# A change to a kernel

A Trainium2 kernel in Tile for eight cores. Each change is traced through the code before it is run; then its result is given, and at the end why.

## The inputs

From the reference program:

~~~python
D_MODEL = 1024
BATCH = 1
SEQ = 256
DEPTH = 1
GRID_W = 64
CTX_LEN = 256
RET_HEADS = 8
RET_QK_DIM = 128
RET_V_DIM = 256
RET_QK = RET_HEADS * RET_QK_DIM
RET_V = RET_HEADS * RET_V_DIM
RET_CHUNK = 128
ROPE_BASE = 10000.0
CONV_DIM = D_MODEL
CONV_WIDTH = 31
N_BRANCHES = 2
N_GROUPS = 4
EXPERTS_PER_GROUP = 8
N_EXPERTS = N_GROUPS * EXPERTS_PER_GROUP
EXPERT_TOP_K = 2
EXPERT_FF = 512
LN_EPS = 1e-5
ALPHA = (2.0 * DEPTH) ** 0.25
BETA = (8.0 * DEPTH) ** -0.25
Q_OFF = 0
K_OFF = Q_OFF + RET_QK
V_OFF = K_OFF + RET_QK
G_OFF = V_OFF + RET_V
GLU_OFF = G_OFF + RET_V
GATE_OFF = GLU_OFF + 2 * CONV_DIM
IN_COLS = GATE_OFF + N_BRANCHES * D_MODEL
kernel_name = 'hybrid_retention_conformer_hmoe_block'
~~~

The reference program's inputs, by name, type and shape, before any split over the cores:

~~~text
x: bfloat16 [1, 256, 1024]
c: bfloat16 [1, 1024]
ctx: bfloat16 [1, 256, 1024]
c_ctx: bfloat16 [1024]
w_ada: bfloat16 [1, 1024, 6144]
b_ada: bfloat16 [1, 6144]
w_in: bfloat16 [1, 1024, 10240]
b_in: bfloat16 [1, 10240]
ret_decay_fwd: bfloat16 [1, 8]
ret_decay_bwd: bfloat16 [1, 8]
w_ret_out: bfloat16 [1, 2048, 1024]
conv_dw: bfloat16 [1, 31, 1024]
conv_dw_b: bfloat16 [1, 1024]
conv_ln_g: bfloat16 [1, 1024]
conv_ln_b: bfloat16 [1, 1024]
w_conv_out: bfloat16 [1, 1024, 1024]
b_conv_out: bfloat16 [1, 1024]
w_mix_out: bfloat16 [1, 1024, 1024]
b_mix_out: bfloat16 [1, 1024]
ln1_g: bfloat16 [1, 1024]
ln1_b: bfloat16 [1, 1024]
w_router_grp: bfloat16 [1, 1024, 4]
b_router_grp: bfloat16 [1, 4]
w_router_exp: bfloat16 [1, 1024, 32]
b_router_exp: bfloat16 [1, 32]
w_exp_gate: bfloat16 [1, 32, 1024, 512]
w_exp_up: bfloat16 [1, 32, 1024, 512]
w_exp_down: bfloat16 [1, 32, 512, 1024]
ln2_g: bfloat16 [1, 1024]
ln2_b: bfloat16 [1, 1024]
~~~

## The kernel

This version passes the check below. Parts that the changes do not touch are left out, as marked.

~~~python
import math
import numpy as np
import ml_dtypes
import concourse.bass as bass
from concourse import mybir
BF = mybir.dt.bfloat16
F32 = mybir.dt.float32
I32 = mybir.dt.int32
AF = mybir.ActivationFunctionType
OP = mybir.AluOpType
AX = mybir.AxisListType
GROUPS = [list(range(8))]
ALPHA = 2.0 ** 0.25
EPS = 1e-5
CAP = 64
XC = 32
GATE = (1, 3, 3, 2)
CHUNKS = ((0, 512), (512, 256), (768, 256))
CORES = ("core_a", "core_b", "hbm")
def input_shard_spec():
    return {
        "w_exp_gate": (None, CORES, None, None),
# ... lines 23 to 35 left out
def _rope_tables():
    t = np.arange(256)
    r = (t // 64).astype(np.float32)
    col = (t % 64).astype(np.float32)
    inv = (10000.0 ** (-np.arange(32, dtype=np.float32) / 32)).astype(np.float32)
    ang = np.concatenate([r[:, None] * inv, col[:, None] * inv], axis=-1)
    ang = np.concatenate([ang, ang], axis=-1)
    cs = np.stack([np.cos(ang).T, np.sin(ang).T], axis=1)
    return np.ascontiguousarray(cs.astype(ml_dtypes.bfloat16))
def kernel(tc, ins, outs):
    nc = tc.nc
    V, S, T, G, SP = nc.vector, nc.scalar, nc.tensor, nc.gpsimd, nc.sync
# ... lines 48 to 50 left out
    with (
        tc.tile_pool(name="sb", bufs=1) as sb,
        tc.tile_pool(name="ps", bufs=1, space=bass.MemoryType.PSUM) as psp,
    ):
# ... lines 55 to 60 left out
        def st(shape, dt, name):
            return sb.tile(shape, dt, name=name, tag=shared.get(name, name))
        turn = [0, 7]
        def ps(shape=None, dt=F32, name="acc"):
            tag = f"acc{turn[0] % turn[1]}"
            turn[0] += 1
            return psp.tile(shape or [128, 512], dt, name=name, tag=tag, bufs=1)
        bulk = []
        gate = [None]
        def big(out_, in_, depth=3):
            d = SP.dma_start(out=out_, in_=in_)
            if len(bulk) >= depth:
                tc.add_manual_dep(d.ins, bulk[-depth].ins.name, sync_dep, reason="limit queued bytes")
            if gate[0] is not None:
                tc.add_manual_dep(d.ins, gate[0].ins.name, sync_dep, reason="queue behind an exchange")
                gate[0] = None
            bulk.append(d)
            return d
# ... lines 79 to 95 left out
        ):
            def xchg(k, dst, pieces, **kw):
                inc = 0
                for d, s in pieces:
                    inc += cc.remote_dma_broadcast_einops(d, s, remote_sem=cc.sems[k], **kw)
                cc.wait_inc(cc.sems[k], inc, acquire=[dst])
# ... lines 102 to 173 left out
            V.memset(lg[:, 6:7], lnscale)
            id_b = st([128, 128], BF, "id_b")
            V.tensor_scalar(id_b[:], iof[:, 0:128], pf[:], None, op0=OP.is_equal)
            id_f = st([128, 128], F32, "id_f")
            V.tensor_scalar(id_f[:], iof[:, 0:128], pf[:], None, op0=OP.is_equal)
# ... lines 179 to 198 left out
            def heat(n):
                p_w = ps()
                for _ in range(n):
                    T.matmul(p_w[:], warm[:, 0:128], warm[:], start=True, stop=True)
# ... lines 203 to 205 left out
            def tr_in(src, p_ts, tt):
                for k in range(8):
                    r_ = T.transpose(p_ts[k // 4][:, k % 4, 128 * tt:128 * tt + 128], src[:, tt, 128 * k:128 * k + 128], id_b[:])
                return r_
            p_xt = [ps([128, 4, 256], BF, "tr") for _ in range(2)]
            tr_in(x_sb, p_xt, 0)
            heat(2)
# ... lines 213 to 222 left out
            tr_in(x_sb, p_xt, 1)
            p_br = ps([128, 64], BF, "tr")
            T.transpose(p_br[:, 0:16], bar[:], id_b[0:16, 0:16])
            T.transpose(p_br[:, 16:26], bcr[:], id_b[0:10, 0:10])
            V.tensor_copy(x_t[:, 0:4, :], p_xt[0][:])
            S.copy(x_t[:, 4:8, :], p_xt[1][:])
            brt = st([128, 26], F32, "brt")
            V.tensor_copy(brt[:], p_br[:, 0:26])
# ... lines 231 to 269 left out
            def small(n):
                for o_, i_ in smalls[:n]:
                    SP.dma_start(out=o_, in_=i_)
                del smalls[:n]
# ... lines 274 to 281 left out
            def load(count):
                for key in todo[:count]:
                    if len(key) == 3:
# ... lines 285 to 287 left out
                        dd[e, kk] = sb.tile([128, 4, 512], BF, name=t_, tag=homes.get(key, t_))
                        big(dd[e, kk][:], ins[nm][0, e].rearrange("(k p) c -> p k c", p=128)[:, 4 * kk:4 * kk + 4, :])
                    else:
# ... lines 291 to 293 left out
                        w_ed[key] = sb.tile([128, 4, wd], BF, name=t_, tag=early[e] if n == 0 else shared[t_])
# ... lines 295 to 305 left out
            def bias4(t_, lo):
                return t_[:, lo:lo + 8].rearrange("p (r m) -> p m r", m=2).unsqueeze(3).to_broadcast([128, 2, 4, 2])
# ... lines 308 to 311 left out
            def modul(dst, src, k, c, act):
                r = 2 * (k // 2) + c
                sc, sh = mt[:, k % 2, 8 + r:9 + r], mt[:, k % 2, r:r + 1]
                if act:
                    S.activation(dst[:, k, :], src[:, k, :], AF.Identity, scale=sc, bias=sh)
                else:
                    V.tensor_scalar(dst[:, k, :], src[:, k, :], sc, sh, op0=OP.mult, op1=OP.add)
# ... lines 319 to 330 left out
            def proj_t(dst, w, act):
                for k in range(8):
                    T.matmul(dst, w[:, k, :], act[:, k, :], start=(k == 0), stop=(k == 7))
            def proj(dst, w, b, act, tt):
                for k in range(8):
                    T.matmul(dst, act[:, k, 128 * tt:128 * tt + 128], w[:, k, :], start=(k == 0), stop=False)
                T.matmul(dst, top[:], brow[:, b, :], start=False, stop=True)
            p_zb = ps()
            proj_t(p_zb[:, 0:256], w_zb, u_t)
            p_cr = ps([128, 64], BF, "tr")
            T.transpose(p_cr[:, 0:32], crow[:], id_b[0:32, 0:32])
            p_d = ps()
            T.matmul(p_d[:, 0:2], ones_b[0:1, 0:128], dec[0:1, :], start=True, stop=True)
# ... lines 344 to 352 left out
            for cb in range(4):
                for a in range(4):
                    T.matmul(p_ws[32 * a:32 * a + 32, 8 * cb:8 * cb + 8], id_b[:, 32 * cb:32 * cb + 32],
                             w_tap[:].rearrange("p (t a) -> p t a", a=4)[:, :, a], start=True, stop=True, tile_position=(0, 32 * a))
            V.tensor_scalar(zsig[:], zsig[:], 0.5, 0.5, op0=OP.mult, op1=OP.add)
# ... lines 358 to 373 left out
            for cb in range(4):
                p_zs = ps()
                for a in range(4):
                    T.matmul(p_zs[32 * a:32 * a + 32, 0:284], id_b[:, 32 * cb:32 * cb + 32], zp[:, a:a + 284], start=True, stop=True,
                             tile_position=(0, 32 * a))
                if cb % 2 == 0:
                    V.tensor_copy(z_st[cb][:], p_zs[:, 0:284])
                else:
                    S.copy(z_st[cb][:], p_zs[:, 0:284])
            p_k = ps()
            proj_t(p_k[:, 0:256], w_k, u_t)
# ... lines 385 to 400 left out
            for t in range(8):
                for cb in range(4):
                    T.matmul(p_cv[32 * cb:32 * cb + 32, 0:256], dgs[:, 8 * cb + t, :], z_st[cb][:, 4 * t:4 * t + 256],
                             start=(t == 0), stop=(t == 7), tile_position=(0, 32 * cb))
            p_ct = [ps([128, 4, 256], BF, "tr") for _ in range(2)]
            for tt in range(2):
                tr_in(c_sb, p_ct, tt)
            p_rot = ps()
            T.matmul(p_rot[:], rot_m[:], qk[:].rearrange("p a t -> p (a t)"), start=True, stop=True)
            p_cb = ps([128, 64], BF, "tr")
            T.transpose(p_cb[:, 0:4], crw[:], id_b[0:4, 0:4])
            ccol = st([128, 4], F32, "ccol")
            V.tensor_copy(ccol[:], p_cb[:, 0:4])
# ... lines 414 to 417 left out
            V.tensor_copy(c_t[:, 0:4, :], p_ct[0][:])
            S.copy(c_t[:, 4:8, :], p_ct[1][:])
            p_v = ps()
            proj(p_v[:, 0:256], w_v, 0, u_t, 0)
            p_st = ps()
            for n, z_ in enumerate((zc, zq)):
                for tt in range(2):
                    T.matmul(p_st[:, 2 * n + tt:2 * n + tt + 1], z_[:, 128 * tt:128 * tt + 128], ones_b[:, 0:1], start=True, stop=True)
            p_zt = ps([128, 2, 128], BF, "tr")
            for tt in range(2):
                T.transpose(p_zt[:, tt, :], zc[:, 128 * tt:128 * tt + 128], id_b[:])
            m_s = st([128, 4], F32, "m_st")
            V.tensor_copy(m_s[:], p_st[:, 0:4])
# ... lines 431 to 480 left out
            for tt in range(2):
                V.tensor_scalar(zn[:, tt, :], p_zt[:, tt, :], rs4[:, tt:tt + 1], zr[:, tt:tt + 1], op0=OP.subtract, op1=OP.mult)
            p_zu = ps([128, 2, 128], BF, "tr")
            for tt in range(2):
                T.transpose(p_zu[:, tt, :], zn[:, tt, :], id_b[:])
            V.tensor_tensor(s_c[:], p_s2[:].rearrange("p (a t) -> p a t", a=2), cmat[:], op=OP.mult)
            zs = st([128, 256], BF, "zs")
# ... lines 488 to 521 left out
            def y_out(dst, it, hf, lhs, w_, scale):
                p_y = ps()
                for n, l_ in enumerate(lhs):
                    T.matmul(p_y[:], l_, w_[n], start=(n == 0), stop=(n == len(lhs) - 1))
                o_ap, p_yv = dst[:, 4 * hf:4 * hf + 4, it, :], p_y[:].rearrange("p (s c) -> p s c", s=4)
                if hf == 0:
                    return V.tensor_copy(o_ap, p_yv) if scale is None else V.tensor_scalar(o_ap, p_yv, scale, None, op0=OP.mult)
                return S.copy(o_ap, p_yv) if scale is None else S.activation(o_ap, p_yv, AF.Copy, scale=scale)
            for it in range(2):
                for hf in range(2):
# ... lines 532 to 541 left out
            T.matmul(p_b[0:32, :], top[:, 0:32], bada[:], start=False, stop=True, tile_position=(0, 0))
            p_rt = ps([128, 2, 2, 128], BF, "tr")
            for it in range(2):
                for vt in range(2):
                    T.transpose(p_rt[:, vt, it, :], ret[:, it, 128 * vt:128 * vt + 128], id_b[:])
            S.copy(ret_t[:], p_rt[:].rearrange("p v i t -> p v (i t)"))
            gab = st([128, 2, 256], F32, "gab")
            p_gt = ps()
# ... lines 550 to 569 left out
            def col_sum(r_t, h):
                p_ys[h] = ps()
                for rr in range(8):
                    T.matmul(p_ys[h][:, 0:128], r_t[:, rr, 128 * h:128 * h + 128], id_b[:], start=(rr == 0), stop=(rr == 7))
            vb = st([128, 5, 256], F32, "vb")
            for n in range(5):
                p_q = ps()
                T.matmul(p_q[:, 0:256], sel_b[:], vrow[:, n, :], start=True, stop=True)
                S.copy(vb[:, n, :], p_q[:, 0:256])
            p_x = ps()
            for j in range(4):
                T.matmul(p_x[32 * j:32 * j + 32, 0:256], id_b[0:32, 0:32], x32[:, 256 * j:256 * j + 256], start=True, stop=True,
                         tile_position=(0, 32 * j))
            xb = st([128, 256], F32, "xb")
# ... lines 584 to 599 left out
            for h in range(2):
                for hf in range(2):
                    p_e = ps()
                    T.matmul(p_e[:], mgt[:, 128 * h:128 * h + 128], w_mx[:, 512 * hf:512 * hf + 512], start=True, stop=True)
                    if hf == 0:
                        V.tensor_copy(mxs[:, h, 512 * hf:512 * hf + 512], p_e[:])
                    else:
                        gate[0] = S.copy(mxs[:, h, 512 * hf:512 * hf + 512], p_e[:])
                xchg((2, 13)[h], r_mx[h][:], [(r_mx[h][:], mxs[:, h, :])], rearrange="R (S p) f -> S (R p) f")
            load(GATE[2])
            mb = st([128, 4, 256], F32, "mb")
            for q in range(3):
                p_q = ps()
                T.matmul(p_q[:, 0:256], sel_f[:, q, :], r_b[:], start=True, stop=True)
                if q == 2:
                    S.add(mb[:, q, :], p_q[:, 0:256], 1.0)
                else:
                    S.copy(mb[:, q, :], p_q[:, 0:256])
            gtm, shf, scf = (mb[:, q, :] for q in range(3))
            bmx, g1, b1, g2, b2 = (vb[:, n, :] for n in range(5))
            vt_ = st([128, 256], F32, "vt_")
            V.tensor_tensor(vt_[:], gtm, bmx, op=OP.mult)
            V.tensor_tensor(xb[:], xb[:], vt_[:], op=OP.add)
            g2s = st([128, 256], F32, "g2s")
            b2s = st([128, 256], F32, "b2s")
            V.tensor_tensor(g2s[:], g1, scf, op=OP.mult)
            V.tensor_tensor(b2s[:], b1, scf, op=OP.mult)
            V.tensor_tensor(b2s[:], b2s[:], shf, op=OP.add)
            heat(6)
            p_mx = ps()
            for h in range(2):
                for j in range(4):
                    T.matmul(p_mx[32 * j:32 * j + 32, 0:256], f16[:, h, :], r_mx[h][:, 256 * j:256 * j + 256],
                             start=(h == 0), stop=(h == 1), tile_position=(0, 32 * j))
            S.activation(expw[:], eps_r[:], AF.Exp)
            def col_norm(r, stt, eps, gain, bias, name):
                sq = st([128, 256], F32, name + "_sq")
                S.activation(sq[:], r, AF.Square, accum_out=stt[:, 1:2])
                V.tensor_scalar(stt[:, 2:3], stt[:, 0:1], -1.0, None, op0=OP.mult)
                p_n = ps()
                T.matmul(p_n[:, 0:3], ones_f[0:1, :], eps, start=True, stop=False)
                T.matmul(p_n[:, 0:3], gsum[:], stt[:, 0:3], start=False, stop=True)
                mv = st([128, 4], F32, name + "_mv")
                V.tensor_copy(mv[:, 0:3], p_n[:, 0:3])
                mv_i = V.scalar_tensor_tensor(mv[:, 3:4], mv[:, 0:1], mv[:, 2:3], mv[:, 1:2], op0=OP.mult, op1=OP.add)
                G.tensor_tensor(mv[:, 3:4], mv[:, 3:4], nhalf[:, 0:1], op=OP.pow)
                t_ = st([128, 256], F32, name + "_t")
                V.scalar_tensor_tensor(t_[:], r, mv[:, 0:1], gain, op0=OP.subtract, op1=OP.mult)
                return t_, mv, mv_i
            uf = st([128, 256], F32, "uf")
            uh = st([128, 256], BF, "uh")
            n1 = st([128, 256], F32, "ln1_r")
            stt1 = st([128, 3], F32, "ln1_st")
            V.tensor_tensor(n1[:], p_mx[:, 0:256], gtm, op=OP.mult)
            V.scalar_tensor_tensor(n1[:], n1[:], 1.0, xb[:], op0=OP.mult, op1=OP.add, accum_out=stt1[:, 0:1])
            t1, mv1, _ = col_norm(n1[:], stt1, eps_r[0:1, 0:3], g2s[:], b2s[:], "ln1")
            p_gf = [ps() for _ in range(2)]
            for j in range(4):
                T.matmul(p_gf[j // 2][:, 256 * (j % 2):256 * (j % 2) + 256], e3[:, j:j + 1].to_broadcast([128, 128]), r_b[:], start=True, stop=True)
            gtfb = st([128, 1024], BF, "gtfb")
            for hf in range(2):
                S.activation(gtfb[:, 512 * hf:512 * hf + 512], p_gf[hf][:], AF.Copy, scale=1.0 / ALPHA)
            V.scalar_tensor_tensor(uf[:], t1[:], mv1[:, 3:4], b2s[:], op0=OP.mult, op1=OP.add)
            gate[0] = V.scalar_tensor_tensor(uh[:], t1[:], mv1[:, 3:4], b2s[:], op0=OP.mult, op1=OP.add)
            xchg(5, u_all[:], [(u_all[:, :, 256 * j:256 * j + 256], uh[32 * j:32 * j + 32, :]) for j in range(4)], repeat="R (h p) f -> S (R p) h f", sizes={"h": 2})
            load(GATE[3])
            p_t = ps()
            for hf in range(2):
                T.transpose(p_t[:, 128 * hf:128 * hf + 128], uf[:].rearrange("p (c n) -> p n c", n=2)[:, hf], id_f[:])
            ut2 = st([128, 2, 128], F32, "ut2")
            V.tensor_copy(ut2[:, 0, :], p_t[:, 0:128])
            S.copy(ut2[:, 1, :], p_t[:, 128:256])
            p_l = ps()
            T.matmul(p_l[0:32, 0:36], ones_f[0:1, 0:32], b_rf[:], start=True, stop=False)
            for n in range(2):
                for j in range(4):
                    T.matmul(p_l[0:32, 0:36], ut2[:, n, 32 * j:32 * j + 32], w_rf[:, 2 * j + n, :], start=False, stop=(n == 1 and j == 3))
            p_es = [psp.tile([128, 512], F32, name=f"p_es{n}", tag=f"acc{3 + n}", bufs=1) for n in range(4)]
            for n in range(9):
                T.matmul(p_es[n % 4][:], warm[:, 0:128], warm[:], start=True, stop=n < 5)
            turn[:] = [0, 3]
            rc = st([32, 16], F32, "rc")
            V.tensor_reduce(rc[:, 0:1], p_l[0:32, 0:4], axis=AX.X, op=OP.max)
            pen = st([32, 4], F32, "pen")
            V.tensor_scalar(pen[:], p_l[0:32, 0:4], rc[:, 0:1], -1e30, op0=OP.is_lt, op1=OP.mult)
            V.tensor_scalar(rc[:, 8:9], rc[:, 0:1], -1.0, None, op0=OP.mult)
            gsm = st([32, 4], F32, "gsm")
            S.activation(gsm[:], p_l[0:32, 0:4], AF.Exp, bias=rc[:, 8:9], accum_out=rc[:, 3:4])
            elm = st([32, 4, 8], F32, "elm")
            elf = elm[:].rearrange("p g e -> p (g e)")
            V.tensor_tensor(elm[:], p_l[0:32, 4:36].rearrange("p (g e) -> p g e", g=4), pen[:].unsqueeze(2).to_broadcast([32, 4, 8]), op=OP.add)
            m8 = st([32, 8], F32, "m8")
            V.max(m8[:], elf)
            V.tensor_tensor(rc[:, 1:2], m8[:, 0:1], m8[:, 1:2], op=OP.subtract)
            S.activation(rc[:, 2:3], rc[:, 1:2], AF.Tanh, scale=0.5)
            S.activation(expw[:], eps_r[:], AF.Silu)
            V.reciprocal(rc[:, 4:5], rc[:, 3:4])
            V.tensor_scalar(rc[:, 5:6], rc[:, 4:5], 0.5, None, op0=OP.mult)
            cmb = st([32, 4, 32], F32, "cmb")
            for n in range(2):
                V.tensor_scalar(cmb[:, n, :], elf, m8[:, n:n + 1], rc[:, 5:6], op0=OP.is_equal, op1=OP.mult)
            V.tensor_tensor(cmb[:, 2, :], cmb[:, 0, :], cmb[:, 1, :], op=OP.subtract)
            V.tensor_tensor(cmb[:, 3, :], cmb[:, 0, :], cmb[:, 1, :], op=OP.add)
            gate[0] = V.scalar_tensor_tensor(cmb[:, 0, :], cmb[:, 2, :], rc[:, 2:3], cmb[:, 3, :], op0=OP.mult, op1=OP.add)
            xchg(6, w_my[:], [(w_my[:], cmb[:, 0, :])], rearrange="R (h p) (S e) -> S (R p) h e", sizes={"h": 2})
            load(99)
            msk = st([128, 2, 4], BF, "msk")
            V.tensor_scalar(msk[:], w_my[:], 0.0, None, op0=OP.is_gt)
            p_c = ps()
            mskf = msk[:].rearrange("p h e -> p (h e)")
            T.matmul(p_c[:, 0:8], tri[:], mskf, start=True, stop=False)
            T.matmul(p_c[:, 4:8], ones_b[:, 0:128], msk[:, 0, :], start=False, stop=True)
            p_n = ps()
            for h in range(2):
                T.matmul(p_n[0:1, 0:4], ones_b[:, 0:1], msk[:, h, :], start=(h == 0), stop=(h == 1))
            pos = st([128, 8], F32, "pos")
            V.tensor_scalar(pos[:], mskf, -1e6, 1e6, op0=OP.mult, op1=OP.add)
            V.tensor_tensor(pos[:], pos[:], p_c[:, 0:8], op=OP.add)
            cnt = st([1, 1], I32, "cnt")
            V.tensor_reduce(cnt[:], p_n[0:1, 0:4], axis=AX.X, op=OP.max)
            p_h0 = psp.tile([128, 512], F32, name="p_h0", tag="res", bufs=1)
            for n in range(4):
                T.matmul(p_h0[:], warm[:, 0:128], u_all[:, 0, 0:512] if n == 0 else warm[:], start=True, stop=n < 3)
            P1 = st([128, 2, 4, CAP], BF, "P1")
            Pw = st([128, 2, 4, CAP], BF, "Pw")
            def one_hot(dst):
                V.tensor_tensor(dst[:].rearrange("p h e c -> p (h e) c"), iof[:, 0:CAP].unsqueeze(1).to_broadcast([128, 8, CAP]),
                                pos[:].unsqueeze(2).to_broadcast([128, 8, CAP]), op=OP.is_equal)
            one_hot(P1)
            NS = 4 * CAP
            xg = st([128, 8, NS], BF, "xg")
            hsb = [st([128, 2, 4, CAP], BF, f"hsb{ep}") for ep in range(2)]
            pwt = st([128, 2, 256], BF, "pwt")
            ysl = [st([128, 2, wd], BF, f"ysl{n}") for n, (_, wd) in enumerate(CHUNKS)]
            def gather(src):
                for kk in range(4):
                    p_g = ps()
                    for k2 in range(2):
                        k = 2 * kk + k2
                        for h in range(2):
                            T.matmul(p_g[:, 256 * k2:256 * k2 + 256], u_all[:, h, 128 * k:128 * k + 128],
                                     src[:, h].rearrange("p e c -> p (e c)"), start=(h == 0), stop=(h == 1))
                    o_ap = xg[:, 2 * kk:2 * kk + 2, :]
                    i_ap = p_g[:].rearrange("p (k s) -> p k s", k=2)
                    if kk % 2 == 0:
                        V.tensor_copy(o_ap, i_ap)
                    else:
                        S.copy(o_ap, i_ap)
            def weigh(src):
                V.tensor_tensor(Pw[:].rearrange("p h e c -> p (h e) c"), src[:].rearrange("p h e c -> p (h e) c"),
                                w_my[:].rearrange("p h e -> p (h e)").unsqueeze(2).to_broadcast([128, 8, CAP]), op=OP.mult)
            def weigh_t():
                for ep in range(2):
                    p_t = ps([128, 2, 128], BF, "tr")
                    for h in range(2):
                        T.transpose(p_t[:, h, :], Pw[:, h, 2 * ep:2 * ep + 2, :].rearrange("p e c -> p (e c)"), id_b[:])
                    S.copy(pwt[:, ep, :].rearrange("p (h t) -> p h t", h=2), p_t[:])
            def gate_up(e):
                p_h = p_h0 if e == 0 else ps()
                def mm(gu, w, f, k, first, last):
                    T.matmul(p_h[:, 256 * gu + CAP * f:256 * gu + CAP * f + CAP], w[e, k // 4][:, k % 4, 128 * f:128 * f + 128],
                             xg[:, k, CAP * e:CAP * e + CAP], start=first, stop=last)
                if e == 0:
                    for k in range(8):
                        for gu, w in ((0, w_eg), (1, w_eu)):
                            for f in range(4):
                                mm(gu, w, f, k, False, (k, gu, f) == (7, 1, 3))
                else:
                    for gu, w in ((0, w_eg), (1, w_eu)):
                        for f in range(4):
                            for k in range(8):
                                mm(gu, w, f, k, k == 0, k == 7)
                hsi = sb.tile([128, 256], F32, name="hsi", tag="hsi", bufs=2)
                S.activation(hsi[:], p_h[:, 0:256], AF.Silu)
                V.tensor_tensor(hsb[e // 2][:, e % 2].rearrange("p f c -> p (f c)"), hsi[:], p_h[:, 256:512], op=OP.mult)
            def down(n, ep):
                lo, wd = CHUNKS[n]
                p_d = ps()
                for f in range(4):
                    for e2 in range(2):
                        e = 2 * ep + e2
                        T.matmul(p_d[64 * e2:64 * e2 + 64, 0:wd], hsb[ep][:, e2, f, :], w_ed[n, e][:, f, :],
                                 start=(f == 0), stop=(f == 3), tile_position=(0, 64 * e2))
                V.tensor_tensor(ysl[n][:, ep, :], p_d[:, 0:wd], gtfb[:, lo:lo + wd], op=OP.mult)
            def es_ap(n, h):
                return p_es[h][:] if n == 0 else p_es[n + 1][:, 256 * h:256 * h + 256]
            def scatter(n, last):
                lo, wd = CHUNKS[n]
                for ep in range(2):
                    for h in range(2):
                        T.matmul(es_ap(n, h), pwt[:, ep, 128 * h:128 * h + 128], ysl[n][:, ep, :],
                                 start=False, stop=last and ep == 1 and (n == 0 or h == 1))
            top_cnt = nc.values_load(cnt[:])
            msend = st([128, 2, 1024], BF, "msend")
            px = msend[:, 0, 0:256].rearrange("p (h e c) -> p h e c", h=2, e=4)
            htok = msend[:, 0, 512:1024]
            pwx = msend[:, 1, 0:256]
            yx = (msend[:, 0, 512:1024], msend[:, 0, 256:512], msend[:, 1, 256:512])
            hx = msend[:, 1, 512:1024].rearrange("p (f s) -> p f s", f=4)
            pos2 = st([128, 8], F32, "pos2")
            def more_in():
                pxf = px.rearrange("p h e c -> p (h e) c")
                V.tensor_tensor(pxf, iof[:, 0:XC].unsqueeze(1).to_broadcast([128, 8, XC]), pos2[:].unsqueeze(2).to_broadcast([128, 8, XC]), op=OP.is_equal)
                for kk in range(2):
                    p_g = ps()
                    for k in range(4):
                        for h in range(2):
                            T.matmul(p_g[:, 128 * k:128 * k + 128], u_all[:, h, 512 * kk + 128 * k:512 * kk + 128 * k + 128],
                                     px[:, h].rearrange("p e c -> p (e c)"), start=(h == 0), stop=(h == 1))
                    (V.tensor_copy, S.copy)[kk](xg[:, 4 * kk:4 * kk + 4, 0:128], p_g[:].rearrange("p (k s) -> p k s", k=4))
                V.tensor_tensor(pxf, pxf, w_my[:].rearrange("p h e -> p (h e)").unsqueeze(2).to_broadcast([128, 8, XC]), op=OP.mult)
                p_gu = [ps() for _ in range(2)]
                for p_h, w in zip(p_gu, (w_eg, w_eu)):
                    for k in range(8):
                        for e in range(4):
                            T.matmul(p_h[XC * e:XC * e + XC, :], xg[:, k, XC * e:XC * e + XC], w[e, k // 4][:, k % 4, :],
                                     start=(k == 0), stop=(k == 7), tile_position=(0, XC * e))
                p_t = ps([128, 2, 128], BF, "tr")
                for h in range(2):
                    T.transpose(p_t[:, h, :], px[:, h].rearrange("p e c -> p (e c)"), id_b[:])
                S.copy(pwx, p_t[:].rearrange("p h t -> p (h t)"))
                for hf in range(2):
                    hsi = sb.tile([128, 256], F32, name="hsi", tag="hsi", bufs=2)
                    S.activation(hsi[:], p_gu[0][:, 256 * hf:256 * hf + 256], AF.Silu)
                    V.tensor_tensor(htok[:, 256 * hf:256 * hf + 256], hsi[:], p_gu[1][:, 256 * hf:256 * hf + 256], op=OP.mult)
                p_f = ps([128, 4, 128], BF, "tr")
                for f in range(4):
                    T.transpose(p_f[:, f, :], htok[:, 128 * f:128 * f + 128], id_b[:])
                S.copy(hx, p_f[:])
            def more_out():
                def spread(n):
                    for h in range(2):
                        T.matmul(es_ap(n, h), pwx[:, 128 * h:128 * h + 128], yx[n], start=False, stop=False)
                for n in range(3):
                    lo, wd = CHUNKS[n]
                    p_d = ps()
                    for f in range(4):
                        for e in range(4):
                            T.matmul(p_d[XC * e:XC * e + XC, 0:wd], hx[:, f, XC * e:XC * e + XC], w_ed[n, e][:, f, :],
                                     start=(f == 0), stop=(f == 3), tile_position=(0, XC * e))
                    V.tensor_tensor(yx[n], p_d[:, 0:wd], gtfb[:, lo:lo + wd], op=OP.mult)
                    if n:
                        spread(n - 1)
                spread(2)
            with tc.If(top_cnt < CAP + XC + 1, preferred_fallthrough_block=False) as most:
                pass
            with most.Else():
                V.tensor_scalar(pos2[:], pos[:], -float(CAP + XC), None, op0=OP.add)
                with tc.For_i(CAP + XC, top_cnt, XC):
                    more_in()
                    more_out()
                    V.tensor_scalar(pos2[:], pos2[:], -float(XC), None, op0=OP.add)
            gather(P1)
            weigh(P1)
            ah = st([128, 256], F32, "ah")
            V.scalar_tensor_tensor(ah[:], n1[:], mv1[:, 0:1], g1, op0=OP.subtract, op1=OP.mult)
            V.scalar_tensor_tensor(ah[:], ah[:], mv1[:, 3:4], b1, op0=OP.mult, op1=OP.add)
            ahh = st([128, 2, 256], BF, "ahh")
            V.tensor_copy(ahh[:, 0, :], ah[:])
            V.tensor_tensor(ahh[:, 1, :], ah[:], ahh[:, 0, :], op=OP.subtract)
            for e in range(4):
                gate_up(e)
                if e == 3:
                    with tc.If(top_cnt < CAP + 1, preferred_fallthrough_block=False) as fits:
                        pass
                    with fits.Else():
                        V.tensor_scalar(pos2[:], pos[:], -float(CAP), None, op0=OP.add)
                        more_in()
                if e == 0:
                    weigh_t()
                if e == 2:
                    p_mo = psp.tile([128, 512], F32, name="p_mo", tag="res", bufs=1)
                    for n in range(2):
                        T.matmul(p_mo[:, 0:256], id_b[:], ahh[:, n, :], start=(n == 0), stop=False)
            def send(n):
                lo, wd = CHUNKS[n]
                scatter(n, True)
                p_e0, p_e1 = es_ap(n, 0), es_ap(n, 1)
                if n == 2:
                    V.tensor_copy(msend[:, 0, lo:lo + wd], p_e0)
                else:
                    S.copy(msend[:, 0, lo:lo + wd], p_e0)
                S.copy(msend[:, 1, lo:lo + wd], p_e1)
                xchg((7, 10, 12)[n], r_m[n][:], [(r_m[n][:], msend[:, :, lo:lo + wd])], rearrange="R (S p) h f -> S (R p) h f")
            down(0, 0)
            down(0, 1)
            down(1, 0)
            with tc.If(top_cnt < CAP + 1, preferred_fallthrough_block=False) as fits:
                pass
            with fits.Else():
                more_out()
            send(0)
            down(1, 1)
            down(2, 0)
            send(1)
            down(2, 1)
            send(2)
            for n, (lo, wd) in enumerate(CHUNKS):
                for h in range(2):
                    for j in range(lo // 256, (lo + wd) // 256):
                        T.matmul(p_mo[32 * j:32 * j + 32, 0:256], f16[:, h, :], r_m[n][:, h, 256 * j - lo:256 * j - lo + 256],
                                 start=False, stop=(h == 1), tile_position=(0, 32 * j))
            fo = st([128, 256], BF, "fo")
            stt2 = st([128, 3], F32, "ln2_st")
            V.tensor_reduce(stt2[:, 0:1], p_mo[:, 0:256], axis=AX.X, op=OP.add)
            t2, mv2, _ = col_norm(p_mo[:, 0:256], stt2, eps_2[0:1, 0:3], g2, b2, "ln2")
            V.scalar_tensor_tensor(fo[:], t2[:], mv2[:, 3:4], b2, op0=OP.mult, op1=OP.add)
            for n in range(2):
                xchg((8, 11)[n], fin[n][:], [(fin[n][:, :, 256 * j:256 * j + 256], fo[64 * n + 32 * j:64 * n + 32 * j + 32, :]) for j in range(2)],
                     repeat="R (h p) f -> S (R p) h f", sizes={"h": 2})
            for n, q in enumerate((SP, S)):
                q.dma_start(out=out[0].rearrange("(h p) c -> p h c", p=128)[:, :, 512 * n:512 * n + 512], in_=fin[n][:])
~~~

## The check

Each version is built for the chip and then run in the instruction-level simulator with its race detector on. The run must end, and the outputs must be finite and agree with the reference within bounds. A version can fail by a data race, a semaphore race, a deadlock, NaN or inf, wrong values, a read of memory that it has not written, or a refusal by the build. The simulator fills memory that was never written with NaN and refuses most reads of bytes that still belong to an earlier tile. Tile gives a tile its slot at its first write; tiles of one tag take their slots in the order in which the code first writes them, while other ready work may be reordered; a deadlock over slots is found when the kernel is built.

## Change 1, to the kernel above

~~~diff
--- before.py
+++ after.py
@@ -798,6 +798,8 @@
             hx = msend[:, 1, 512:1024].rearrange("p (f s) -> p f s", f=4)
             pos2 = st([128, 8], F32, "pos2")
             def more_in():
+                kept = list(turn)
+                turn[:] = [0, 2]
                 pxf = px.rearrange("p h e c -> p (h e) c")
                 V.tensor_tensor(pxf, iof[:, 0:XC].unsqueeze(1).to_broadcast([128, 8, XC]), pos2[:].unsqueeze(2).to_broadcast([128, 8, XC]), op=OP.is_equal)
                 for kk in range(2):
@@ -826,7 +828,10 @@
                 for f in range(4):
                     T.transpose(p_f[:, f, :], htok[:, 128 * f:128 * f + 128], id_b[:])
                 S.copy(hx, p_f[:])
+                turn[:] = kept
             def more_out():
+                kept = list(turn)
+                turn[:] = [0, 2]
                 def spread(n):
                     for h in range(2):
                         T.matmul(es_ap(n, h), pwx[:, 128 * h:128 * h + 128], yx[n], start=False, stop=False)
@@ -841,6 +846,7 @@
                     if n:
                         spread(n - 1)
                 spread(2)
+                turn[:] = kept
             with tc.If(top_cnt < CAP + XC + 1, preferred_fallthrough_block=False) as most:
                 pass
             with most.Else():
@@ -857,9 +863,13 @@
             ahh = st([128, 2, 256], BF, "ahh")
             V.tensor_copy(ahh[:, 0, :], ah[:])
             V.tensor_tensor(ahh[:, 1, :], ah[:], ahh[:, 0, :], op=OP.subtract)
+            turn[0] = 1
             for e in range(4):
+                if e == 3:
+                    turn[0] = 0
                 gate_up(e)
                 if e == 3:
+                    turn[0] = 2
                     with tc.If(top_cnt < CAP + 1, preferred_fallthrough_block=False) as fits:
                         pass
                     with fits.Else():
~~~

### Trace

1. Hunks in order.
 - `more_in` saves `turn` and sets `[0, 2]`, so its six `ps()` tiles take tags acc0 and acc1 only.
 - `more_in` restores `turn` at its end.
 - `more_out` does the same for its three `p_d` tiles, restoring after `spread(2)`.
 - `turn[0] = 1` is set before the expert loop, `turn[0] = 0` before `gate_up(3)`, and `turn[0] = 2` after it. Only PSUM tags acc0 to acc2 are affected. No semaphore, shape or SBUF tile changes.

2. Names. `turn` is an outer list changed by item assignment, so the nested functions need no `nonlocal`. `kept = list(turn)` is a copy, so the restore is a true one. Both saves happen with modulus 3, and `turn[:] = kept` brings the 3 back. The modulus cannot leak into `down` or `col_norm`.

3. Tags after the change. `turn[:] = [0, 3]` precedes `p_c` (acc0) and `p_n` (acc1), leaving 2. The loop block restores 2. `gather(P1)` takes acc2, acc0, acc1, acc2. From 1, `weigh_t` takes acc1 and acc2; `gate_up(1)` takes acc0, `gate_up(2)` takes acc1, and `gate_up(3)`, reset to 0, takes acc0. From 2, `down(0,0)` takes acc2, `down(0,1)` acc0, `down(1,0)` acc1, `down(1,1)` acc2, `down(2,0)` acc0, `down(2,1)` acc1, and ln2's `p_n` acc2. The `p_es` tiles keep acc3 to acc6, and `res` keeps the eighth bank, so no tag gains a second user that lives long.

4. Does any new reuse in the expert loop need a release that comes too late? `gate_up(3)` in acc0 follows `gate_up(1)`, whose readers are `S.activation(hsi...)` and the `V.tensor_tensor` into `hsb`. Neither needs expert 3. `weigh_t` in acc1 and acc2 follows gather tiles read only by the copies into `xg`. Those copies also precede the expert matmuls by data. Each release depends on earlier work only.

5. `more_in` with two tags: `p_g` takes acc0 and acc1, `p_gu[0]` acc0, `p_gu[1]` acc1, `p_t` acc0, `p_f` acc1. With three tags, `p_t` displaced the second `p_g`. Now it displaces `p_gu[0]`, while that tile's readers stand later in the code: `S.activation(hsi[:], p_gu[0][:, 256 * hf:...], AF.Silu)`. Does this close a cycle?

6. Following the dependencies: the first transpose into `p_t` waits for both Silu activations. Each activation needs only the finished `p_gu[0]` matmuls and a slot of `hsi`, which has `bufs=2`. The earlier `hsi` tiles are freed by multiplies that precede this call. Two activations fit in two slots, so neither needs `htok` to be written first. `S.copy(pwx, p_t[:]...)` stands before them on the same engine, but it is not ready, and other ready work may be reordered ahead of it. First writes within one tag are held to code order. So the activations run, acc0 is freed, the transposes run, and the copy follows.

7. Could the shared `msend` tile add an edge back? Suppose even that the `htok` multiply had to follow the `pwx` copy. The copy waits for `p_t`, which waits for the activations, and the activations do not wait for the multiplies. `p_f` in acc1 waits for `p_gu[1]`, read by those multiplies, and `p_f` reads `htok` anyway. No edge returns.

8. `more_out`: `p_d` takes acc0, acc1, acc0. The third waits for the multiply into `yx[0]`, which needs nothing from the third. `spread(0)` reads `yx[0]` and writes `p_es[0]` and `p_es[1]`, outside these tags. The holders at entry are `down(0,1)` and `down(1,0)`, released by their `ysl` multiplies before the block.

9. Conditional block after `gate_up(3)`: its first `p_g` needs acc0, held by expert 3's `p_h`. That tile's readers precede the block in code, so the wait points backwards. In the original the three-tag rotation also reached expert 3's bank inside the block. When the block is skipped, acc2's last holder is `weigh_t`'s second tile and `down(0,0)` takes it. The loop's second trip reuses acc0 and acc1 after `more_out` has read them.

10. Stale accumulation in reused banks: the Trainium skill's PSUM page says a first matmul clears written bits over its bank and quadrants. Every `p_gu` and `p_d` group starts with `start=(... == 0)` in its own column quadrant, and `p_g` column groups run one after another. Every column read is written. `p_es` and `p_h0`, which rely on earlier bits, keep their tags.

11. Weighing: the riskiest access is `p_t` in `p_gu[0]`'s bank. The line closing it is `name="hsi", tag="hsi", bufs=2`, which lets both Silu reads finish without `p_t`. What remains is slot scheduling inside a block behaving differently from the stated order rule. A pass is forecast.

Verdict before the run: it passes the check (chance of passing: 84 in 100).

### Result

The version deadlocked.

~~~text
concourse.bass_interp.DeadlockException: Deadlock detected!
Tile tr_1177 (needed by I-1178, InstMatmult from kernel.py::821) is waiting for a slot of tag 'acc0' of pool 'ps' (bufs=1); all of that tag's slots are held by acc_1111.
If the tiles on a line above must be live at the same time, raise bufs= for their tag or give some of them another tag.
Core 0, ins I-1179, InstMatmult from kernel.py::821 deadlocked waiting for instruction I-1178, InstMatmult from kernel.py::821 to start in instruction I-1179
Core 0, ins I-1180, InstTensorCopy from kernel.py::822 deadlocked waiting for instruction I-1179, InstMatmult from kernel.py::821 to complete in instruction I-1180
Core 0, ins I-1180, InstTensorCopy from kernel.py::822 deadlocked waiting for instruction I-1178, InstMatmult from kernel.py::821 to complete in instruction I-1180
Core 0, ins I-1182, InstActivation from kernel.py::825 deadlocked waiting for instruction I-1180, InstTensorCopy from kernel.py::822 to start in instruction I-1182
Core 0, ins I-1183, InstTensorTensor from kernel.py::826 deadlocked waiting for instruction I-1182, InstActivation from kernel.py::825 to complete in instruction I-1183
Core 0, ins I-1185, InstActivation from kernel.py::825 deadlocked waiting for instruction I-1182, InstActivation from kernel.py::825 to start in instruction I-1185
Core 0, ins I-1186, InstTensorTensor from kernel.py::826 deadlocked waiting for instruction I-1185, InstActivation from kernel.py::825 to complete in instruction I-1186
Core 0, ins I-1186, InstTensorTensor from kernel.py::826 deadlocked waiting for instruction I-1183, InstTensorTensor from kernel.py::826 to start in instruction I-1186
Core 0, ins I-1188, InstMatmult from kernel.py::829 deadlocked waiting for instruction I-1183, InstTensorTensor from kernel.py::826 to complete in instruction I-1188
Core 0, ins I-1188, InstMatmult from kernel.py::829 deadlocked w
~~~

## Trying a fix

Tile tr_1177 is `p_t` in `more_in`: its transposes (I-1178, I-1179) want acc0, held by acc_1111, which is `p_gu[0]`. The copy into `pwx` (I-1180) waits for the transposes. Both Silu reads of `p_gu[0]` (I-1182, I-1185) stand behind that copy on the ScalarE: I-1182 waits for I-1180 to start. Acc0 is therefore never freed. Step 6 wrongly let the activations pass the copy. `turn[:] = [0, 2]` in `more_in` set this off, since `p_t`, the fifth tile, now gets acc0. A repair must put the readers of `p_gu[0]` before the transposes and their copy. Moving those lines below the `hsi` loop does so and keeps the two tags. `p_f` already follows the multiplies, and `more_out` reads acc0 before its third `p_d`. The message is cut after I-1188.

~~~diff
--- before.py
+++ after.py
@@ -817,12 +817,12 @@
                             T.matmul(p_h[XC * e:XC * e + XC, :], xg[:, k, XC * e:XC * e + XC], w[e, k // 4][:, k % 4, :],
                                      start=(k == 0), stop=(k == 7), tile_position=(0, XC * e))
+                for hf in range(2):
+                    hsi = sb.tile([128, 256], F32, name="hsi", tag="hsi", bufs=2)
+                    S.activation(hsi[:], p_gu[0][:, 256 * hf:256 * hf + 256], AF.Silu)
+                    V.tensor_tensor(htok[:, 256 * hf:256 * hf + 256], hsi[:], p_gu[1][:, 256 * hf:256 * hf + 256], op=OP.mult)
                 p_t = ps([128, 2, 128], BF, "tr")
                 for h in range(2):
                     T.transpose(p_t[:, h, :], px[:, h].rearrange("p e c -> p (e c)"), id_b[:])
                 S.copy(pwx, p_t[:].rearrange("p h t -> p (h t)"))
-                for hf in range(2):
-                    hsi = sb.tile([128, 256], F32, name="hsi", tag="hsi", bufs=2)
-                    S.activation(hsi[:], p_gu[0][:, 256 * hf:256 * hf + 256], AF.Silu)
-                    V.tensor_tensor(htok[:, 256 * hf:256 * hf + 256], hsi[:], p_gu[1][:, 256 * hf:256 * hf + 256], op=OP.mult)
                 p_f = ps([128, 4, 128], BF, "tr")
                 for f in range(4):
~~~

Both Silu reads now precede the transposes and the copy, so acc0 is freed even if every engine keeps code order. `p_t` still takes acc0 and `p_f` acc1, and `pwx`, `htok` and `hx` occupy separate bytes of `msend`. No tile or space is added. The remaining risk is a second slot cycle hidden by this one, at `more_out` or the reset rotation around `gate_up(3)`; counted in code order, each holder there is read before its successor, so a pass is likely. Chance of passing: 90 in 100.

The patched version passed the check.

The pass confirms that moving the `p_t` lines behind the `hsi` loop frees acc0. The patch cures the fault and keeps the two tags. The transposes start only after the Silu reads end, but the change had already required that by giving `p_t` the bank of `p_gu[0]`. "now gets acc0" is false: `p_t` had acc0 already, and `p_gu[0]` moved there from acc1. "must" is too strong: by the code, `p_t` ahead of `p_gu` also serves.

## Why change 1 failed

The deciding rule: a displaced tile's readers must not wait, by data or by an order that the scheduler keeps on an engine, for an instruction that needs the new tile. Here the Silu reads of `p_gu[0]` wait for the copy that reads `p_t`. No printed data dependency joins `pwx` to `hsi`, so that edge is same-engine order, read from the message. In the original kernel three tags protected the same lines: `p_t` displaced the second `p_g`, already read by `S.copy`.

On a chip. The build stops while the instructions are being ordered, so no program exists and nothing reaches a chip.

The trace in hindsight. Step 6 went wrong. Step 5 had found the exact spot: `p_t` displaces `p_gu[0]` "while that tile's readers stand later in the code". Step 6 then took a permission to reorder, "other ready work may be reordered ahead of it", as a promise for two ScalarE instructions. Reading `S.copy(pwx, ...)` and `S.activation(hsi[:], p_gu[0]...)` in code order, both on `S`, would have shown the risk. The patched version swaps these two and leaves the rotation as it was.

Step 7 tested a different edge, from the `htok` multiply to the copy, and missed the one from activation to copy. Step 11 repeated step 6's claim. The tag recount in steps 3 and 5 holds. Step 8 gave its entry holders only for the later `more_out` call; in the loop they are `more_in`'s `p_t` (acc0) and `p_f` (acc1).

To carry over. When a change cuts the number of rotating PSUM tags, list for each new tile the displaced tile's last readers, and check that none waits by data for a writer or reader of the new tile. Where one merely stands behind such an instruction on the same engine, the wait is a risk: do not rely on the scheduler reordering the two.
